# A change to a kernel

A Trainium2 kernel in raw Bass. Each change is traced through the code before it is run; then its result is given, and at the end why.

## The inputs

From the reference program:

~~~python
D_MODEL = 1024
BATCH = 1
SEQ = 256
DEPTH = 2
DEC_BATCH = 8
DEC_SEQ = 8
PAST_LEN = 2048
PAGE_SIZE = 128
N_PAIRS = DEPTH // 2
D_A = D_MODEL // 2
CONV_A = 31
D_INNER = D_MODEL
SSM_HEADDIM = 64
SSM_HEADS = D_INNER // SSM_HEADDIM
SSM_GROUPS = 2
SSM_STATE = 128
SSM_CONV = 4
CONV_DIM = D_INNER + 2 * SSM_GROUPS * SSM_STATE
SSD_CHUNK = 128
HEAD_DIM = 64
N_HEADS = (D_MODEL // 2) // HEAD_DIM
N_KV = 2
ROT_DIM = HEAD_DIM // 4
ROPE_THETA = 500000.0
IDX_HEADS = 4
IDX_DIM = 64
TOPK_MAX = 256
Q_BLOCK = 128
D_D = D_MODEL // 2
CONV_D = 3
D_FF = 2816
N_EXPERTS = 8
TOP_K = 2
EPS = 1e-6
NEG = -1e30
E_SPLIT = [D_A, D_A, D_INNER, CONV_DIM, SSM_HEADS]
O_SPLIT = [N_HEADS * HEAD_DIM, N_KV * HEAD_DIM, N_KV * HEAD_DIM, IDX_HEADS * IDX_DIM, IDX_DIM, IDX_HEADS, D_D, D_D, D_D]
E_IN = sum(E_SPLIT)
O_IN = sum(O_SPLIT)
E_MIX = D_A + D_INNER
O_MIX = N_HEADS * HEAD_DIM + D_D
kernel_name = 'hybrid_conformer_ssd_dsa_decoder_step'
F32 = jnp.float32
~~~

The reference program's inputs, by name, type and shape:

~~~text
x_prompt: float32 [1, 256, 1024]
x_sample: float32 [8, 8, 1024]
state_conv_a: float32 [1, 8, 30, 512]
state_ssm: float32 [1, 8, 16, 64, 128]
state_conv_b: float32 [1, 8, 3, 1536]
cache_k: float32 [1, 160, 128, 2, 64]
cache_v: float32 [1, 160, 128, 2, 64]
cache_kidx: float32 [1, 160, 128, 64]
state_conv_d: float32 [1, 8, 2, 512]
page_table: int32 [8, 16]
e_norm_mix: float32 [1, 1024]
e_w_in: float32 [1, 1024, 3600]
e_conv_a_w: float32 [1, 31, 512]
e_conv_a_b: float32 [1, 512]
e_ln_a_g: float32 [1, 512]
e_ln_a_b: float32 [1, 512]
e_conv_b_w: float32 [1, 4, 1536]
e_conv_b_b: float32 [1, 1536]
e_dt_bias: float32 [1, 16]
e_a_log: float32 [1, 16]
e_d_skip: float32 [1, 16]
e_ssm_norm: float32 [1, 1024]
e_w_out: float32 [1, 1536, 1024]
e_norm_ffn: float32 [1, 1024]
e_w_gate: float32 [1, 1024, 2816]
e_w_up: float32 [1, 1024, 2816]
e_w_down: float32 [1, 2816, 1024]
o_norm_mix: float32 [1, 1024]
o_w_in: float32 [1, 1024, 2628]
o_q_norm: float32 [1, 64]
o_k_norm: float32 [1, 64]
o_kidx_g: float32 [1, 64]
o_kidx_b: float32 [1, 64]
o_conv_d_w: float32 [1, 3, 512]
o_w_out: float32 [1, 1024, 1024]
o_norm_ffn: float32 [1, 1024]
o_w_router: float32 [1, 1024, 8]
o_b_router: float32 [1, 8]
o_we_gate: float32 [1, 8, 1024, 2816]
o_we_up: float32 [1, 8, 1024, 2816]
o_we_down: float32 [1, 8, 2816, 1024]
~~~

## The kernel

This version passes the check below. Parts that the changes do not touch are left out, as marked.

~~~python
from contextlib import ExitStack
import concourse.bass as bass
from concourse import mybir
from concourse.alu_op_type import AluOpType as ALU
F32 = mybir.dt.float32
I32 = mybir.dt.int32
U32 = mybir.dt.uint32
ACT = mybir.ActivationFunctionType
AX = mybir.AxisListType.X
ds = bass.ds
P = 128
D = 1024
KD = D // P
SEQ = 256
NB = 8
NT = 8
NS = NB * NT
T = SEQ + NS
TILES = [(0, 0, P), (1, P, P), (2, 2 * P, NS)]
DA = 512
CA = DA // P
WA = 31
XC = 12
WB = 4
NH = 16
HP = 64
NG = 2
NST = 128
DFF = 2816
FS = 256
NSTEP = DFF // FS
NE = 8
PAST = 2048
PAGE = 128
N_POOL = 160
NPG = PAST // PAGE
KEYS = PAST + NT
TOPP = 64
TOPS = 256
EPS = 1e-6
NEG = -1e30
TAKEN = -3e38
CAP = 128
NOVER = 2 * T // CAP - 1
NQ = 8
HD = 64
E_IN = 2 * DA + D + XC * P + NH
O_IN = 512 + 128 + 128 + 256 + 64 + 4 + 3 * DA
CONST = {}
_at = 0
for _n, _w in (("ident", 128), ("ones", 128), ("tri_p", 128), ("tri_s", 64), ("last_s", 64), ("mask_p", 128),
               ("mask_s", 64), ("causal", 512), ("new_ok", 8), ("new_neg", 8), ("cos", 24), ("sin", 24),
               ("batch", 8), ("slots", 128), ("half", 3), ("head_row", 16 * 128)):
    CONST[_n] = (_at, _w)
    _at += _w
NCONST = _at
def constants():
    import numpy as np
    c = np.zeros((P, NCONST), np.float32)
    def put(name, a):
        o, w = CONST[name]
        a = np.asarray(a, np.float32).reshape(a.shape[0], -1)
        c[:a.shape[0], o:o + a.shape[1]] = a
    i = np.arange(P)
    j = np.arange(NS)
    put("ident", np.eye(P))
    put("ones", np.ones((P, P)))
    put("tri_p", i[:, None] <= i[None, :])
# ... lines 69 to 91 left out
RING = 0
SLOT = 4096
STEP = 8 * FS * 2 + 2 * D
NSLOT = 4
TAIL = RING + 4 * SLOT
FIXED = RING + NSLOT * STEP
class Own:
    def __init__(self, eng, semaphore):
        self.eng, self.semaphore, self.n = eng, semaphore, 0
    def mark(self, ins):
        ins.then_inc(self.semaphore, 1)
        self.n += 1
    def wait(self, behind=0):
        if self.n > behind:
            self.eng.wait_ge(self.semaphore, self.n - behind)
    def link(self, ins):
        self.mark(ins)
        self.wait()
def step_program(nc, inp, out):
    with ExitStack() as ctx:
        arena = ctx.enter_context(nc.sbuf_tensor("arena", [P, 53000], F32))
        psum = ctx.enter_context(nc.psum_tensor("psum", [P, 8 * 512], F32))
        sems = {}
        def sem(name):
            if name not in sems:
                sems[name] = ctx.enter_context(nc.semaphore(name))
            return sems[name]
        where = [FIXED]
        def at(off, *dims):
            n = 1
            for d in dims:
                n *= d
            v = arena[:, off:off + n]
            if len(dims) == 2:
                v = v.rearrange("p (a b) -> p a b", a=dims[0])
            elif len(dims) == 3:
                v = v.rearrange("p (a b c) -> p a b c", a=dims[0], b=dims[1])
            elif len(dims) == 4:
                v = v.rearrange("p (a b c d) -> p a b c d", a=dims[0], b=dims[1], c=dims[2])
            return v
        def new(*dims):
            n = 1
            for d in dims:
                n *= d
            v = at(where[0], *dims)
            where[0] += n
            assert where[0] <= 53000, where[0]
            return v
        def bank(i, *dims):
            v = psum[:, 512 * i:512 * i + 512]
            if dims:
                n = 1
                for d in dims:
                    n *= d
                v = psum[:, 512 * i:512 * i + n]
                if len(dims) == 2:
                    v = v.rearrange("p (a b) -> p a b", a=dims[0])
                elif len(dims) == 3:
                    v = v.rearrange("p (a b c) -> p a b c", a=dims[0], b=dims[1])
            return v
        const = new(NCONST)
        K = {n: const[:, o:o + w] for n, (o, w) in CONST.items()}
        ident = K["ident"]
        ones = K["ones"]
        causal = K["causal"].rearrange("p (a b) -> p a b", a=2)
# ... lines 157 to 159 left out
        HEAD_ROW = FIXED + CONST["head_row"][0]
        x = new(3, D)
        HT = where[0]
# ... lines 163 to 176 left out
        FREE = where[0]
# ... lines 178 to 181 left out
        XBC = where[0]
        xbc_p = new(XC, WB - 1 + SEQ)
        xbc_s = new(XC, NB, WB - 1 + NT)
        Z = where[0]
        z = new(3, D)
        XT = where[0]
# ... lines 188 to 192 left out
        TMP = TAIL + XC * T + 3 * NG * NST
# ... lines 194 to 221 left out
        def slot(s):
            o = RING + s * STEP
            return at(o, KD, FS), at(o + KD * FS, KD, FS), at(o + 2 * KD * FS, 2, D)
# ... lines 225 to 231 left out
        WORK = where[0]
# ... lines 233 to 244 left out
        ZB = where[0]
# ... lines 246 to 253 left out
        tail_dp, tail_ds = at(ZB + 3 * 1092 + 3 * 4 * P, DA), at(ZB + 3 * 1092 + 3 * 4 * P + DA, DA)
        squares1 = at(ZB + 3 * 1092, 3, 640)
        din_t = at(ZB + 3 * 1092, CA, T)
        where[0] = ZB
        relu_s = [new(KEYS) for _ in range(2)]
        relu_p = at(ZB, 4, SEQ)
        sc_p = at(ZB + 4 * SEQ, 2, SEQ)
        kidx = [at(RING + 3 * 4096 + 1024 * i, NPG, HD) for i in range(2)]
        kidxT = [at(RING + 3 * 4096 + 2048 + 1024 * i, NPG // 2, P) for i in range(2)]
        B3 = ZB
        probs = at(B3, KEYS)
        k_pages = [at(B3 + KEYS, NPG, P), at(HEAD_ROW, NPG, P)]
        k_T = at(RING + 4 * SLOT, PAST)
        v_pages = [at(RING + 3 * 4096 + 2048 * i, NPG, P) for i in range(2)]
        probsT = at(HT, 17, P)
        probs_p = at(B3, 8, SEQ)
        probs_pT = at(HT, 8, 2, P)
        sel = at(FREE, 3, NE, CAP)
        moe_silu = at(FREE + 3 * NE * CAP, 2, CAP)
        moe_ff = at(FREE + 3 * NE * CAP + 2 * CAP, 4, CAP)
        MH = FREE + 3 * NE * CAP + 6 * CAP
        moe_h = at(MH, NE, KD, CAP)
        moe_y = at(MH, NE, D)
        xn3 = at(MH + NE * D, 3, D)
        selT = at(HT, NE, T)
        where[0] = MH + NE * D + 3 * D
        logits, routed, gate, rank = new(3, NE), new(3, NE), new(3, NE), new(3, NE)
        top, first, second = new(3, 8), new(3, NE), new(3, NE)
        top_i = new(3, 8).bitcast(U32)
        top_f = new(3, 8)
        counts, more, before = new(NE), [new(NE), new(NE)], new(NE)
        upto = [new(16), new(16)]
        over_e, over_at, over_rank = new(NOVER + 1), new(NOVER), new(3, 1)
        over_i = new(NOVER + 1).bitcast(I32)
        gap, e_gap, g_one, g_two = new(3), new(3), new(3), new(3)
        pieces1 = [(5, 512, 512), (0, 1024, 68), (1, 0, 512), (2, 1092, 512), (3, 2116, 512), (4, 1604, 512)]
        def piece1(p):
            return at(RING + p * SLOT, KD, 512)
        RSTD = [1, 6, 7, 10]
        ONCE = {
            "vector": ["dt_abs_ready", "dA_ready", "ua_centred", "ua_normed", "c_pad_ready", "dA_rows_ready",
                       "tok_cleared", "ki_centred", "din_free", "cd_last_ready", "conv_d_ready", "q_packed",
                       "sc_p_taken", "work_s_ready", "rep_ready", "bias_s_ready", "routed_ready", "gap_ready", "over_ready"
                       ],
            "scalar": ["dt_log_ready", "squares_ready", "decs_ready", "qk_squared", "ki_squared", "ws_ready",
                       "e_gap_ready"],
            "tensor": ["paramsT_mm", "dt_mm", "tails_mm", "mean_mm", "var_mm", "inter_mm", "dA_sum_mm", "stateT1_mm",
                       "wsT_mm", "isum_mm", "logits_mm", "rank_mm"],
        }
        done = {engine: 0 for engine in ONCE}
        def reached(name):
            for engine, names in ONCE.items():
                if name in names:
                    return sem(engine + "_reached"), names.index(name) + 1
        def reaches(name):
            for engine, names in ONCE.items():
                if name in names:
                    assert names[done[engine]] == name, name
                    done[engine] += 1
                    return sem(engine + "_reached"), 1
        def while_overflow(eng, body):
            eng.wait_ge(*reached("over_ready"))
            n = eng.value_load(over_i[0:1, NOVER:NOVER + 1], min_val=0, max_val=NOVER)
            with eng.Fori(0, NOVER) as w:
                with eng.If(w < n):
                    body(w)
# ... lines 320 to 326 left out
        def piece(n):
            return at(RING + (n % 4) * SLOT, 8, 512)
        @block.sync
        def _(sp):
# ... lines 331 to 342 left out
            def ff_step(names, e, j):
                g, u, dn = slot(j % NSLOT)
                for dst, name, rows_ in ((g, names[0], False), (u, names[1], False), (dn, names[2], True)):
                    w = inp[name][0] if e is None else inp[name][0, e]
                    if e is not None and not isinstance(e, int):
                        w = inp[name][0, ds(e, 1)]
                        src = (w[:, j * FS:(j + 1) * FS, :].rearrange("e (k p) n -> p (e k) n", p=P) if rows_ else
                               w[:, :, j * FS:(j + 1) * FS].rearrange("e (k p) n -> p (e k) n", p=P))
                    else:
                        src = (w[j * FS:(j + 1) * FS, :].rearrange("(k p) n -> p k n", p=P) if rows_ else
                               w[:, j * FS:(j + 1) * FS].rearrange("(k p) n -> p k n", p=P))
                    sp.dma_start(dst, src).then_inc(sem(f"weights{j % NSLOT}"), 16)
# ... lines 355 to 365 left out
            for b in range(NB):
                if b >= 2:
                    sp.wait_ge(sem("kidxT_mm"), 2 * (b - 1))
                with sp.Fori(0, NPG) as j:
                    page = sp.value_load(pages.bitcast(I32)[0:1, ds(j + b * NPG, 1)], min_val=0, max_val=N_POOL - 1)
                    sp.dma_start(kidx[b % 2][:, ds(j, 1), :], inp["cache_kidx"][0, ds(page, 1)].rearrange("a p d -> p a d")
                                 ).then_inc(sem(f"kidx{b % 2}"), 16)
            def w_out1(h, p):
                w = inp["o_w_out"][0, :, 512 * h:512 * h + 512]
                dst = piece1(p)
                for g in range(2):
                    sp.dma_start(dst[64 * g:64 * g + 64, 0:4, :],
                                 w[256 * g:256 * g + 256, :].rearrange("(r d) n -> d r n", d=HD)).then_inc(sem(f"out{h}"), 16)
                sp.dma_start(dst[:, 4:8, :], w[512:, :].rearrange("(k p) n -> p k n", p=P)).then_inc(sem(f"out{h}"), 16)
# ... lines 380 to 387 left out
            for b in range(NB):
# ... lines 389 to 391 left out
                with sp.Fori(0, NPG) as j:
                    page = sp.value_load(pages.bitcast(I32)[0:1, ds(j + b * NPG, 1)], min_val=0, max_val=N_POOL - 1)
                    sp.dma_start(k_pages[b % 2][:, ds(j, 1), :],
                                 inp["cache_k"][0, ds(page, 1)].rearrange("a p g d -> p a (g d)")
                                 ).then_inc(sem(f"kidx{b % 2}"), 16)
                    sp.dma_start(v_pages[b % 2][:, ds(j, 1), :],
                                 inp["cache_v"][0, ds(page, 1)].rearrange("a p g d -> p a (g d)")
                                 ).then_inc(sem(f"v_in{b % 2}"), 16)
            sp.wait_ge(sem("pv_mm"), NB)
# ... lines 401 to 416 left out
            def overflow(w):
                e = sp.value_load(over_i[0:1, ds(w, 1)], min_val=0, max_val=NE - 1)
                sp.wait_ge(sem("moe_down_mm"), w + NE)
                for j in range(NSTEP):
                    if j >= NSLOT:
                        sp.wait_ge(sem("ff_used"), w * NSTEP + NE * NSTEP + NSTEP + j - 3)
                    ff_step(moe_w, e, j)
# ... lines 424 to 426 left out
            def load(dst, src, signal):
                pool.dma_start(dst, src).then_inc(sem(signal), 16)
# ... lines 429 to 448 left out
            def rsqrt(dst, src, n, count):
                pool.wait_ge(sem("ms_ready"), count)
                pool.tensor_tensor(dst, src, K["half"][:, 0:1].to_broadcast([P, n]) if n > 3 else K["half"][:, 0:n],
                                   ALU.pow).then_inc(sem("rstd_ready"), 1)
# ... lines 453 to 511 left out
        def _(act):
            own = Own(act, sem("act_step"))
            def norm(k, xn=xn):
                for i, t0, n in TILES:
                    act.activation(xn[0:n, i, :], x[0:n, i, :], ACT.Square,
                                   accum_out=ss[0:n, i:i + 1]).then_inc(sem("ss_ready"), 1)
            def copy(dst, src, signal):
                act.activation(dst, src, ACT.Copy).then_inc(sem(signal), 1)
            act.wait_ge(sem("x_in"), 48)
            act.wait_ge(sem("cleared"), 2)
# ... lines 522 to 617 left out
            def silu(dst, src, gate_mm, done, value):
                act.wait_ge(sem(gate_mm), value)
                act.activation(dst, src, ACT.Silu).then_inc(sem(done), 1)
# ... lines 621 to 643 left out
            copy(v_tok, tok[:, :, 640:768], "v_ready")
            act.activation(w_idx, tok[:, :, 1088:1092], ACT.Copy,
                           scale=4 ** -0.5 * HD ** -0.5).then_inc(sem("v_ready"), 1)
            for g in range(9):
# ... lines 648 to 681 left out
            act.wait_ge(*reached("wsT_mm"))
            act.activation(ws, bank(7, 2, NS), ACT.Copy).then_inc(*reaches("ws_ready"))
            for i in range(2):
                act.wait_ge(sem("nmx_p_ready"), i + 1)
# ... lines 686 to 700 left out
                if b % 2:
                    q = b // 2
                    act.wait_ge(sem("nmx_ready"), q + 1)
                    if q:
                        act.wait_ge(sem("pt_mm"), 5 * q)
                    act.activation(probs, psum[:, 0:KEYS], ACT.Exp, bias=nmx[:, 0:1], scale=HD ** -0.5,
                                   accum_out=sums[:, 0:1]).then_inc(sem("exp_ready"), 1)
                    for g in range(5):
                        act.wait_ge(sem("pt_mm"), 5 * q + g + 1)
                        if q:
                            act.wait_ge(sem("pv_mm"), 2 * q)
                        if g < 4:
                            copy(probsT[:, 4 * g:4 * g + 4, :], bank(5 + g % 2, 4, P), "pt_ready")
                        else:
                            copy(probsT[0:NT, 16, :], bank(5)[0:NT, 0:P], "pt_ready")
            act.wait_ge(sem("x_ready"), 18)
            norm(3, xn3)
            act.wait_ge(*reached("gap_ready"))
            act.activation(e_gap, gap, ACT.Exp).then_inc(*reaches("e_gap_ready"))
            for e in range(NE):
                act.wait_ge(sem("selT_mm"), e + 1)
                copy(selT[:, e, :], bank(4 + e % 2)[:, 0:T], "selT_ready")
            def expert(n, y_out):
                for m in range(2 * NSTEP):
                    act.wait_ge(sem("ff_ready"), n * 2 * NSTEP + 2 * NSTEP + m - 1)
                    silu(moe_silu[:, m % 2, :], bank(2 + 2 * (m % 2))[:, 0:CAP], "ff_gate_mm", "ff_silu",
                         n * 2 * NSTEP + 2 * NSTEP + m + 1)
                act.wait_ge(sem("moe_down_mm"), n + 1)
                act.activation(y_out, bank(1).unsqueeze(1), ACT.Copy).then_inc(sem("moe_y1"), 1)
            with act.Fori(0, NE) as e:
                expert(e, moe_y[:, ds(e, 1), 512:1024])
            def overflow(w):
                n = w + NE
                act.wait_ge(sem("selT_mm"), n + 1)
                copy(selT[:, 0, :], bank(4)[:, 0:T], "selT_ready")
                expert(n, moe_y[:, 1:2, 512:1024])
            while_overflow(act, overflow)
        @block.tensor
        def _(pe):
            def mm(dst, w, m, start, stop):
                return pe.matmul(dst, w, m, start=start, stop=stop)
            def norm(k, xn=xn):
                for i, t0, n in TILES:
                    pe.wait_ge(sem("xn_ready"), 3 * k + i + 1)
                    for g in range(2):
                        for c in range(4):
                            ins = pe.transpose(bank(2 * i + g, 4, n)[:, c, :],
                                               xn[0:n, i, (4 * g + c) * P:(4 * g + c + 1) * P], ident[0:n, 0:n])
                        ins.then_inc(sem("xnT_mm"), 1)
            pe.wait_ge(sem("const_in"), 16)
            pe.wait_ge(sem("params_in"), 16 * 12)
            for c in range(CA):
                pe.transpose(bank(6)[:, 37 * c:37 * c + 37], param_rows[0:37, c * P:(c + 1) * P], ident[0:37, 0:37])
            for c in range(XC):
                pe.transpose(bank(6)[:, 148 + 5 * c:153 + 5 * c], param_rows[0:5, 512 + c * P:512 + (c + 1) * P],
                             ident[0:5, 0:5])
            for c in range(KD):
                ins = pe.transpose(bank(6)[:, 208 + 5 * c:213 + 5 * c],
                                   param_rows[0:5, 2048 + c * P:2048 + (c + 1) * P], ident[0:5, 0:5])
            ins.then_inc(*reaches("paramsT_mm"))
            pe.wait_ge(sem("states_in"), 48)
            for c in range(XC):
                ins = pe.transpose(bank(7)[:, 24 * c:24 * c + 24], state_b[0:24, c * P:(c + 1) * P], ident[0:24, 0:24])
            ins.then_inc(sem("stateT_mm"), 1)
            pe.wait_ge(sem("params_ready"), 3)
            pe.wait_ge(sem("halo_ready"), 1)
            for h in range(2):
                for c in range(CA):
                    ins = pe.transpose(bank(6 + h)[:, 120 * c:120 * c + 120], state_a[0:120, h, c * P:(c + 1) * P],
                                       ident[0:120, 0:120])
                ins.then_inc(sem("stateT_mm"), 1)
            norm(0)
            pe.wait_ge(sem("hT_ready"), 6)
            pe.wait_ge(sem("halo_ready"), 9)
            def arrived(n):
                pe.wait_ge(sem(f"piece{n % 4}"), 16 * (n // 4 + 1))
# ... lines 777 to 814 left out
            for c in range(CA):
                cc = slice(c * P, (c + 1) * P)
                pe.transpose(bank(3)[0:64, cc], u_last[:, c, :], ident)
                pe.transpose(bank(4)[0:30, cc], u_p[:, c, 256:286], ident)
            for c in range(XC):
                cc = slice((c % 4) * P, (c % 4 + 1) * P)
                pe.transpose(bank(5 + c // 4)[0:3, cc], xbc_p[:, c, 256:259], ident)
                ins = pe.transpose(bank(c // 4)[0:24, cc], xbc_last[:, c, :], ident)
            ins.then_inc(*reaches("tails_mm"))
            pe.wait_ge(sem("ua_ready"), CA)
# ... lines 825 to 833 left out
            for g in range(9):
# ... lines 835 to 838 left out
                for c in range(4 if k < 2 else 2):
                    ins = pe.transpose(bank([5, 6, 7, 0, 1, 2][g % 6])[0:n, c * P:(c + 1) * P],
                                       xbcT[:, 4 * k + c, t0:t0 + n], ident)
                ins.then_inc(sem("xT_mm"), 1)
            pe.wait_ge(sem("x_tok_ready"), 9)
            pe.wait_ge(*reached("dA_ready"))
            pe.wait_ge(*reached("ua_normed"))
            for i, t0, n in TILES:
# ... lines 847 to 862 left out
                for q in range(4):
                    v = bank(2 + q, 4, n)[0:n]
                    for h in range(4):
                        pe.matmul(v[:, h, :], head_row[0:16, 4 * q + h, 0:n], cumT[0:16, 0:n], start=(h == 0),
                                  stop=False, skip_group_check=True)
                    ins = pe.matmul(v, ident[0:n, 0:n], mask.unsqueeze(1).to_broadcast([n, 4, n]), start=False,
                                    stop=True, skip_group_check=True)
                    ins.then_inc(sem("arow_mm"), 1)
# ... lines 871 to 888 left out
                if i == 1:
                    pe.wait_ge(sem("p_state_ready"), 4)
                    for g in range(2):
                        for c in range(4):
                            ins = pe.transpose(bank(4 + g, 4, P)[:, c, :], p_state[:, (4 * g + c) * P:(4 * g + c + 1) * P], ident)
                        ins.then_inc(sem("p_ssmT_mm"), 1)
                if i == 2:
# ... lines 896 to 901 left out
                    for b in range(NB):
                        pe.wait_ge(sem(f"h_old{b % 2}"), 16 * (b // 2 + 1))
                        for g in range(2):
# ... lines 905 to 908 left out
                            for c in range(4):
                                ins = pe.transpose(bank(4 + g, 4, P)[:, c, :], h_old[b % 2][:, 4 * g + c, :], ident)
                            ins.then_inc(sem("h_oldT_mm"), 1)
                        pe.wait_ge(*reached("c_pad_ready"))
# ... lines 913 to 947 left out
            for m in range(2 * NSTEP + 1):
                if m < 2 * NSTEP:
# ... lines 950 to 953 left out
                    for w, b_, signal in ((g, 6, "ff_gate_mm"), (u, 7, "ff_up_mm")):
                        if m:
                            pe.wait_ge(sem("ff_silu" if b_ == 6 else "ff_ready"), m)
                        for k in range(KD):
                            ins = mm(bank(b_)[:, 0:T], w[:, k, q * P:(q + 1) * P], hT[:, k, :], k == 0, k == KD - 1)
# ... lines 959 to 983 left out
            for (p, c0, nc_), b0, signal in zip(pieces1[3:], (0, 4, 0), ("din_mm", "cg_mm", "bg_mm")):
# ... lines 985 to 995 left out
                if signal == "din_mm":
                    pe.wait_ge(sem("tok_ready"), 8)
                    pe.wait_ge(sem("rot_ready"), 3)
                    for g in range(9):
# ... lines 1000 to 1003 left out
                        for r in range(4 if k < 2 else 2):
                            src = (q_tok[0:n, i, r, :] if k == 0 else qi_tok[0:n, i, r, :] if k == 1 else
                                   tok[0:n, i, 512:640] if r == 0 else ki_tok[0:n, i, :])
                            ins = pe.transpose(bank(4 + k)[:, r * n:(r + 1) * n], src, ident[0:n, 0:n])
                        ins.then_inc(sem("rotT_mm"), 1)
            pe.wait_ge(sem("cd_ready"), 2 * CA)
            for c in range(CA):
                ins = pe.transpose(bank(7)[0:2, c * P:(c + 1) * P], cd_p[:, c, SEQ:SEQ + 2], ident)
            ins.then_inc(sem("tails1_mm"), 1)
            pe.wait_ge(*reached("cd_last_ready"))
            for c in range(CA):
                ins = pe.transpose(bank(4)[0:16, c * P:(c + 1) * P], cd_last[:, c, :], ident)
            ins.then_inc(sem("tails1_mm"), 1)
            pe.wait_ge(*reached("conv_d_ready"))
# ... lines 1018 to 1025 left out
            for b in range(NB):
                pe.wait_ge(sem(f"kidx{b % 2}"), 16 * NPG * (b // 2 + 1))
                for g in range(2):
                    if b:
                        pe.wait_ge(sem("kidxT_ready"), 2 * b - 1 + g)
                    for c in range(4):
                        j = 8 * g + 2 * c
                        ins = pe.transpose(bank(5 + g, 4, P)[:, c, :],
                                           kidx[b % 2][:, j:j + 2, :].rearrange("p a b -> p (a b)"), ident)
                    ins.then_inc(sem("kidxT_mm"), 1)
                pe.wait_ge(sem("kidxT_ready"), 2 * b + 2)
# ... lines 1037 to 1046 left out
            for g in range(2):
                ins = pe.transpose(bank(7)[:, NS * g:NS * g + NS], rep[0:NS, g, :], ident[0:NS, 0:NS])
            ins.then_inc(*reaches("wsT_mm"))
            pe.wait_ge(*reached("ws_ready"))
# ... lines 1051 to 1057 left out
            for i in range(2):
# ... lines 1059 to 1066 left out
                for q in range(4):
                    if 4 * i + q >= 2:
                        pe.wait_ge(sem("pt_prompt_ready"), 4 * i + q - 1)
                    for h in range(2 * q, 2 * q + 2):
                        for kc in range(2):
                            ins = pe.transpose(bank(4 + q % 2, 2, 2, P)[:, h % 2, kc, :], probs_p[:, h, kc * P:(kc + 1) * P], ident)
                    ins.then_inc(sem("pt_prompt_mm"), 1)
                pe.wait_ge(sem("pt_prompt_ready"), 4 * i + 4)
# ... lines 1075 to 1083 left out
            for b in range(NB):
                q = b // 2
                pe.wait_ge(sem(f"kidx{b % 2}"), 16 * NPG * (NB // 2 + b // 2 + 1))
                for g in range(4):
# ... lines 1088 to 1092 left out
                    for c in range(4):
                        ins = pe.transpose(bank(5 + g % 2, 4, P)[:, c, :], k_pages[b % 2][:, 4 * g + c, :], ident)
                    ins.then_inc(sem("kT_mm"), 1)
                if b % 2 == 0 and b:
# ... lines 1097 to 1104 left out
                if b % 2:
# ... lines 1106 to 1112 left out
                    for g in range(5):
                        if g >= 2:
                            pe.wait_ge(sem("pt_ready"), 5 * q + g - 1)
                        for c in range(4 if g < 4 else 1):
                            w = P if g < 4 else NT
                            k0 = (4 * g + c) * P
                            ins = pe.transpose(bank(5 + g % 2)[0:w, c * P:(c + 1) * P], probs[:, k0:k0 + w], ident)
                        ins.then_inc(sem("pt_mm"), 1)
                    pe.wait_ge(sem("pt_ready"), 5 * q + 5)
# ... lines 1122 to 1134 left out
            for h, p in ((0, 5), (1, 4)):
                pe.wait_ge(sem(f"out{h}"), 48)
                for i, t0, n in TILES:
                    for k in range(KD):
                        ins = mm(bank(3 * h + i)[0:n, :], mix1T[:, k, t0:t0 + n], piece1(p)[:, k, :], k == 0, k == KD - 1)
                    ins.then_inc(sem("out1_mm"), 1)
            norm(3, xn3)
            pe.wait_ge(sem("hT_ready"), 24)
            for i, t0, n in TILES:
                for k in range(KD):
                    ins = mm(bank(6)[0:n, NE * i:NE * i + NE], hT[:, k, t0:t0 + n], w_router[:, k, :], k == 0, k == KD - 1)
            ins.then_inc(*reaches("logits_mm"))
            pe.wait_ge(*reached("routed_ready"))
            for i, t0, n in TILES:
                for j in range(i + 1):
                    nj = TILES[j][2]
                    ins = mm(bank(7)[0:n, NE * i:NE * i + NE], (ones if j < i else K["tri_p"])[0:nj, 0:n],
                             routed[0:nj, j, :], j == 0, j == i)
            for j in range(3):
                nj = TILES[j][2]
                ins = mm(bank(7)[:, 3 * NE:4 * NE], ones[0:nj, :], routed[0:nj, j, :], j == 0, j == 2)
            ins.then_inc(*reaches("rank_mm"))
            def gather(n, e, banks_):
                pe.wait_ge(sem("sel_ready"), 3 * n + 3)
                for g in range(2):
                    for c in range(4):
                        for i, t0, rows_ in TILES:
                            ins = mm(bank(banks_ + g, 4, P)[:, c, :], xn3[0:rows_, i, (4 * g + c) * P:(4 * g + c + 1) * P],
                                     sel[0:rows_, i, e, :], i == 0, i == 2)
                    ins.then_inc(sem("moe_h_mm"), 1)
            def turn_sel(n, e, b_):
                pe.wait_ge(sem("gated_ready"), 3 * n + 3)
                for i, t0, rows_ in TILES:
                    ins = pe.transpose(bank(b_)[:, t0:t0 + rows_], sel[0:rows_, i, e, :], ident[0:rows_, 0:rows_])
                ins.then_inc(sem("selT_mm"), 1)
            def back(experts):
                for i, t0, rows_ in TILES:
                    for h in range(2):
                        for q, (e, at_) in enumerate(experts):
                            ins = mm(bank(2 + 2 * i + h)[0:rows_, :], selT[:, e, t0:t0 + rows_],
                                     moe_y[:, at_, 512 * h:512 * h + 512], q == 0, q == len(experts) - 1)
                        ins.then_inc(sem("back_mm"), 1)
            for e in range(NE):
                if e >= 2:
                    pe.wait_ge(sem("moe_h_ready"), 2 * e - 2)
                gather(e, e, 2 * (e % 2))
            for e in range(NE):
                if e >= 2:
                    pe.wait_ge(sem("selT_ready"), e - 1)
                turn_sel(e, e, 4 + e % 2)
            pe.wait_ge(sem("moe_h_ready"), 2 * NE)
            pe.wait_ge(sem("selT_ready"), NE)
            def expert(n, h_in):
                for m in range(2 * NSTEP + 1):
                    if m < 2 * NSTEP:
                        j, q = m // 2, m % 2
                        g, u, dn = slot(j % NSLOT)
                        loads = 3 if j % NSLOT < 3 else 2
                        if q == 0:
                            pe.wait_ge(sem(f"weights{j % NSLOT}"), n * (48 * loads) + 48 * (loads + j // NSLOT + 1))
                        if m >= 2:
                            pe.wait_ge(sem("ff_ready"), n * 2 * NSTEP + 2 * NSTEP + m - 1)
                        for w, b_, signal in ((g, 2 + 2 * q, "ff_gate_mm"), (u, 3 + 2 * q, "ff_up_mm")):
                            for k in range(KD):
                                ins = mm(bank(b_)[:, 0:CAP], w[:, k, q * P:(q + 1) * P],
                                         h_in(k), k == 0, k == KD - 1)
                            ins.then_inc(sem(signal), 1)
                    if m:
                        c = m - 1
                        dn = slot((c // 2) % NSLOT)[2]
                        pe.wait_ge(sem("ff_ready"), n * 2 * NSTEP + 2 * NSTEP + m)
                        for h in range(2):
                            ins = mm(bank(h)[0:CAP, :], moe_ff[:, c % 4, :], dn[:, c % 2, 512 * h:512 * h + 512],
                                     c == 0, c == 2 * NSTEP - 1)
                            if c % 2 and h == 1 and c < 2 * NSTEP - 1:
                                ins.then_inc(sem("ff_used"), 1)
                            elif c == 2 * NSTEP - 1:
                                ins.then_inc(sem("moe_down_mm" if h == 1 else "ff_used"), 1)
            with pe.Fori(0, NE) as e:
                expert(e, lambda k: moe_h[:, ds(e, 1), k, :].rearrange("p a b -> p (a b)"))
            pe.wait_ge(sem("moe_y0"), NE)
            pe.wait_ge(sem("moe_y1"), NE)
            back([(e, e) for e in range(NE)])
            def overflow(w):
                n = w + NE
                pe.wait_ge(sem("y_out_ready"), 6 * w + 6)
                gather(n, 0, 2)
                turn_sel(n, 0, 4)
                pe.wait_ge(sem("moe_h_ready"), 2 * n + 2)
                pe.wait_ge(sem("selT_ready"), n + 1)
                expert(n, lambda k: moe_h[:, 0, k, :])
                pe.wait_ge(sem("moe_y0"), n + 1)
                pe.wait_ge(sem("moe_y1"), n + 1)
                back([(0, 1)])
            while_overflow(pe, overflow)
        @block.vector
        def _(dve):
# ... lines 1232 to 1271 left out
            def tokens(a, c):
                return a[:, c, 0:SEQ], a[:, c, SEQ:T].rearrange("p (b t) -> p b t", b=NB)
# ... lines 1274 to 1297 left out
                def per_head(a):
                    return a[0:n].unsqueeze(2).to_broadcast([n, NH, HP])
# ... lines 1300 to 1395 left out
            def residual(first_bank, order, mm_signal, done):
                for q, (i, h) in enumerate(order):
                    n = TILES[i][2]
                    if mm_signal:
                        dve.wait_ge(sem(mm_signal), q + 1)
                    v = x[0:n, i, 512 * h:512 * h + 512]
                    dve.tensor_tensor(v, v, bank(first_bank + q)[0:n, :], ALU.add).then_inc(sem(done), 1)
# ... lines 1403 to 1482 left out
            for g in range(2):
                dve.tensor_tensor(rep[0:NS, g, :].rearrange("p (b h t) -> p b h t", b=4, h=4),
                                  ident[0:NS, 32 * g:32 * g + 32].rearrange("p (b t) -> p b t", b=4).unsqueeze(2).to_broadcast([NS, 4, 4, 8]),
                                  w_idx[0:NS, 2, :].unsqueeze(1).unsqueeze(3).to_broadcast([NS, 4, 4, 8]), ALU.mult
                                  ).then_inc(sem("wsT_ready"), 1)
            def choose(work, count):
                for _ in range(count // 8):
                    own.link(dve.max(best[0:work.shape[0]], work))
                    own.link(dve.match_replace(work, best[0:work.shape[0]], work, TAKEN))
# ... lines 1492 to 1500 left out
            for i in range(2):
                choose(sc_p[:, i, :], TOPP)
            own.link(dve.tensor_scalar(bias_p, sc_p, -2e38, NEG, ALU.is_gt, ALU.mult))
            dve.tensor_tensor(bias_p, bias_p, causal, ALU.min).then_inc(*reaches("sc_p_taken"))
            dve.wait_ge(*reached("sc_p_taken"))
# ... lines 1506 to 1525 left out
            dve.tensor_copy(rep[0:NS].rearrange("p q (b g t) -> p (q b) g t", b=2, g=8),
                            ident[0:NS, 0:NS].rearrange("p (b t) -> p b t", b=NB).unsqueeze(2).to_broadcast([NS, NB, 8, NT])
                            ).then_inc(*reaches("rep_ready"))
            dve.wait_ge(*reached("work_s_ready"))
            choose(work_s[0:NS, :], TOPS)
            dve.tensor_scalar(work_s[0:NS, :], work_s[0:NS, :], -2e38, NEG, ALU.is_gt, ALU.mult).then_inc(*reaches("bias_s_ready"))
            for q in range(NB // 2):
                dve.wait_ge(sem("masked_mm"), q + 1)
# ... lines 1534 to 1545 left out
            residual(0, [(i, h) for h in range(2) for i in range(3)], "out1_mm", "x_ready")
            norm(3, vecD[:, :, 4], xn3)
            for a in (logits, routed, gate, rank):
                own.mark(dve.memset(a.rearrange("p a b -> p (a b)"), 0.0))
# ... lines 1550 to 1563 left out
            for i in range(3):
                for k, a in ((0, first), (1, second)):
                    own.mark(dve.tensor_scalar(a[:, i, :], K["slots"][:, 0:NE], top_f[:, i, k:k + 1], None, ALU.is_equal))
            own.wait()
            own.mark(dve.tensor_tensor(routed[:, 0:2], first[:, 0:2], second[:, 0:2], ALU.add))
            dve.tensor_tensor(routed[0:NS, 2], first[0:NS, 2], second[0:NS, 2], ALU.add).then_inc(*reaches("routed_ready"))
            dve.tensor_tensor(gap, top[:, :, 1], top[:, :, 0], ALU.subtract).then_inc(*reaches("gap_ready"))
            dve.wait_ge(*reached("e_gap_ready"))
            own.link(dve.tensor_scalar(g_one, e_gap, 1.0, None, ALU.add))
            own.link(dve.reciprocal(g_one, g_one))
            own.link(dve.tensor_tensor(g_two, g_one, e_gap, ALU.mult))
            own.mark(dve.tensor_tensor(first, first, g_one.unsqueeze(2).to_broadcast([P, 3, NE]), ALU.mult))
            own.mark(dve.tensor_tensor(second, second, g_two.unsqueeze(2).to_broadcast([P, 3, NE]), ALU.mult))
            own.wait()
            own.link(dve.tensor_tensor(gate, first, second, ALU.add))
            dve.wait_ge(*reached("rank_mm"))
            own.mark(dve.tensor_scalar(rank[:, 0:2], bank(7)[:, 0:16].rearrange("p (a b) -> p a b", a=2), -1.0, None, ALU.add))
            own.mark(dve.tensor_scalar(rank[0:NS, 2], bank(7)[0:NS, 16:24], -1.0, None, ALU.add))
            own.wait()
            own.link(dve.tensor_copy(counts, bank(7)[:, 3 * NE:4 * NE]))
            own.mark(dve.tensor_scalar(more[0], counts, float(CAP), None, ALU.is_gt))
            own.mark(dve.tensor_scalar(more[1], counts, 2.0 * CAP, None, ALU.is_gt))
            own.mark(dve.memset(upto[0][:, 0:8], 0.0))
            own.mark(dve.memset(upto[1][:, 0:8], 0.0))
            own.wait()
            own.link(dve.tensor_tensor(more[0], more[0], more[1], ALU.add))
            own.link(dve.tensor_copy(upto[0][:, 8:16], more[0]))
            for k, shift in enumerate((1, 2, 4)):
                own.link(dve.tensor_tensor(upto[(k + 1) % 2][:, 8:16], upto[k % 2][:, 8:16],
                                           upto[k % 2][:, 8 - shift:16 - shift], ALU.add))
            total = upto[1][:, 8:16]
            for w in range(NOVER):
                own.mark(dve.tensor_scalar(before, total, float(w), 0.0, ALU.is_le, ALU.add, accum_out=over_e[:, w:w + 1]))
                own.wait()
                own.mark(dve.tensor_tensor(before, before, more[0], ALU.mult))
                own.wait()
                own.link(dve.reduce_sum(over_at[:, w:w + 1], before, AX))
                own.link(dve.tensor_scalar(over_at[:, w:w + 1], over_at[:, w:w + 1], -float(CAP), float(CAP * (w + 1)),
                                           ALU.mult, ALU.add))
            own.link(dve.tensor_copy(over_e[:, NOVER:NOVER + 1], total[:, 7:8]))
            dve.tensor_copy(over_i, over_e).then_inc(*reaches("over_ready"))
            def slots(rank_of, weight, e, done):
                for i, t0, n in TILES:
                    dve.tensor_scalar(sel[0:n, i, e, :], K["slots"][0:n, 0:CAP], rank_of(i)[0:n], weight(i)[0:n],
                                      ALU.is_equal, ALU.mult).then_inc(sem(done), 1)
            def column(a, e):
                return lambda i: a[:, i, e:e + 1] if isinstance(e, int) else a[:, i, ds(e, 1)]
            def slot_features(n, e, banks_):
                for g in range(2):
                    dve.wait_ge(sem("moe_h_mm"), 2 * n + g + 1)
                    dve.tensor_tensor(moe_h[:, e, 4 * g:4 * g + 4, :], bank(banks_ + g, 4, P)[:, :, 0:CAP],
                                      vecD[:, 4 * g:4 * g + 4, 4:5].to_broadcast([P, 4, CAP]), ALU.mult
                                      ).then_inc(sem("moe_h_ready"), 1)
            def expert(n, y_out):
                for m in range(2 * NSTEP):
                    dve.wait_ge(sem("ff_up_mm"), n * 2 * NSTEP + 2 * NSTEP + m + 1)
                    dve.wait_ge(sem("ff_silu"), n * 2 * NSTEP + 2 * NSTEP + m + 1)
                    dve.tensor_tensor(moe_ff[:, m % 4, :], moe_silu[:, m % 2, :], bank(3 + 2 * (m % 2))[:, 0:CAP],
                                      ALU.mult).then_inc(sem("ff_ready"), 1)
                dve.wait_ge(sem("moe_down_mm"), n + 1)
                dve.tensor_copy(y_out, bank(0).unsqueeze(1)).then_inc(sem("moe_y0"), 1)
            for e in range(NE):
                slots(column(rank, e), column(routed, e), e, "sel_ready")
            for e in range(NE):
                slot_features(e, e, 2 * (e % 2))
            for e in range(NE):
                slots(column(rank, e), column(gate, e), e, "gated_ready")
            with dve.Fori(0, NE) as e:
                expert(e, moe_y[:, ds(e, 1), 0:512])
            order = [(i, h) for i in range(3) for h in range(2)]
            residual(2, order, "back_mm", "y_out_ready")
            def overflow(w):
                n = w + NE
                e = dve.value_load(over_i[0:1, ds(w, 1)], min_val=0, max_val=NE - 1)
                dve.tensor_tensor(over_rank, rank[:, :, ds(e, 1)], over_at[:, ds(w, 1)].unsqueeze(1).to_broadcast([P, 3, 1]),
                                  ALU.subtract).then_inc(sem("over_step"), 1)
                dve.wait_ge(sem("over_step"), w + 1)
                slots(lambda i: over_rank[:, i, :], column(routed, e), 0, "sel_ready")
                slot_features(n, 0, 2)
                slots(lambda i: over_rank[:, i, :], column(gate, e), 0, "gated_ready")
                expert(n, moe_y[:, 1:2, 0:512])
                for q, (i, h) in enumerate(order):
                    rows_ = TILES[i][2]
                    dve.wait_ge(sem("back_mm"), 6 * w + 7 + q)
                    v = x[0:rows_, i, 512 * h:512 * h + 512]
                    ins = dve.tensor_tensor(v, v, bank(2 + q)[0:rows_, :], ALU.add)
                    ins.then_inc(sem("y_out_ready"), 1)
            while_overflow(dve, overflow)
INS = ['x_prompt', 'x_sample', 'state_conv_a', 'state_ssm', 'state_conv_b', 'cache_k', 'cache_v', 'cache_kidx',
       'state_conv_d', 'page_table', 'e_norm_mix', 'e_w_in', 'e_conv_a_w', 'e_conv_a_b', 'e_ln_a_g', 'e_ln_a_b',
       'e_conv_b_w', 'e_conv_b_b', 'e_dt_bias', 'e_a_log', 'e_d_skip', 'e_ssm_norm', 'e_w_out', 'e_norm_ffn',
       'e_w_gate', 'e_w_up', 'e_w_down', 'o_norm_mix', 'o_w_in', 'o_q_norm', 'o_k_norm', 'o_kidx_g', 'o_kidx_b',
       'o_conv_d_w', 'o_w_out', 'o_norm_ffn', 'o_w_router', 'o_b_router', 'o_we_gate', 'o_we_up', 'o_we_down']
OUTS = [("y_prompt", (1, SEQ, D)), ("y_sample", (NB, NT, D)), ("p_conv_a", (1, 1, WA - 1, DA)),
        ("p_ssm", (1, 1, NH, HP, NST)), ("p_conv_b", (1, 1, WB - 1, XC * P)), ("p_k", (1, 1, SEQ, 2, HD)),
        ("p_v", (1, 1, SEQ, 2, HD)), ("p_kidx", (1, 1, SEQ, HD)), ("p_conv_d", (1, 1, 2, DA)),
        ("s_conv_a", (1, NB, WA - 1, DA)), ("s_ssm", (1, NB, NH, HP, NST)), ("s_conv_b", (1, NB, WB - 1, XC * P)),
        ("s_k", (1, NB, NT, 2, HD)), ("s_v", (1, NB, NT, 2, HD)), ("s_kidx", (1, NB, NT, HD)),
        ("s_conv_d", (1, NB, 2, DA))]
def kernel(**inputs):
    import numpy as np
    from concourse import bacc
# ... lines 1666 to 1670 left out
    inp = {n: nc.dram_tensor(n, a.shape, mybir.dt.from_np(a.dtype), kind="ExternalInput").ap()
           for n, a in arrays.items()}
    out = {n: nc.dram_tensor(n, s, F32, kind="ExternalOutput").ap() for n, s in OUTS}
# ... lines 1674 to 1677 left out
~~~

## The check

Each version is built for the chip and then run in the instruction-level simulator with its race detector on. The run must end, and the outputs must be finite and agree with the reference within bounds. A version can fail by a data race, a semaphore race, a deadlock, NaN or inf, wrong values, a read of memory that it has not written, or a refusal by the build. The simulator fills memory that was never written with NaN and refuses most reads of bytes that still belong to an earlier tile. The race detector takes semaphore waits and drains, with what follows from them, as order. Queue order serves between TensorE's matmuls and transposes, except in the row-tile case below; on another engine it does not order a compute instruction's write after an earlier compute instruction's read, whatever the distance. It also counts as data races, when nothing orders them, two engines on one PSUM bank and 32-partition quadrant, reads included; two matmuls from different row tiles of one tiling mode into one bank and quadrant; and two Pool instructions in which different Q7 cores both read or both write the same 16 partitions, the cores being counted from each operand's start partition. A wait on an engine's compute instruction covers its earlier compute instructions. Most reads of SBUF or PSUM bytes last written under another tensor's name are refused, padding included.

## Change 1, to the kernel above

~~~diff
--- before.py
+++ after.py
@@ -40,8 +40,9 @@
 EPS = 1e-6
 NEG = -1e30
 TAKEN = -3e38
-CAP = 128
-NOVER = 2 * T // CAP - 1
+CAP = 104
+NBLOCK = -(-T // CAP)
+NOVER = (2 * T - 1) // CAP
 NQ = 8
 HD = 64
 E_IN = 2 * DA + D + XC * P + NH
@@ -272,7 +273,7 @@
         moe_silu = at(FREE + 3 * NE * CAP, 2, CAP)
         moe_ff = at(FREE + 3 * NE * CAP + 2 * CAP, 4, CAP)
         MH = FREE + 3 * NE * CAP + 6 * CAP
-        moe_h = at(MH, NE, KD, CAP)
+        moe_h = at(MH, NE, KD, P)[:, :, :, 0:CAP]
         moe_y = at(MH, NE, D)
         xn3 = at(MH + NE * D, 3, D)
         selT = at(HT, NE, T)
@@ -281,7 +282,7 @@
         top, first, second = new(3, 8), new(3, NE), new(3, NE)
         top_i = new(3, 8).bitcast(U32)
         top_f = new(3, 8)
-        counts, more, before = new(NE), [new(NE), new(NE)], new(NE)
+        counts, more, before = new(NE), [new(NE) for _ in range(NBLOCK - 1)], new(NE)
         upto = [new(16), new(16)]
         over_e, over_at, over_rank = new(NOVER + 1), new(NOVER), new(3, 1)
         over_i = new(NOVER + 1).bitcast(I32)
@@ -719,21 +720,21 @@
             act.activation(e_gap, gap, ACT.Exp).then_inc(*reaches("e_gap_ready"))
             for e in range(NE):
                 act.wait_ge(sem("selT_mm"), e + 1)
-                copy(selT[:, e, :], bank(4 + e % 2)[:, 0:T], "selT_ready")
+                copy(selT[0:CAP, e, :], bank(4 + e % 2)[0:CAP, 0:T], "selT_ready")
             def expert(n, y_out):
                 for m in range(2 * NSTEP):
                     act.wait_ge(sem("ff_ready"), n * 2 * NSTEP + 2 * NSTEP + m - 1)
                     silu(moe_silu[:, m % 2, :], bank(2 + 2 * (m % 2))[:, 0:CAP], "ff_gate_mm", "ff_silu",
                          n * 2 * NSTEP + 2 * NSTEP + m + 1)
                 act.wait_ge(sem("moe_down_mm"), n + 1)
-                act.activation(y_out, bank(1).unsqueeze(1), ACT.Copy).then_inc(sem("moe_y1"), 1)
+                act.activation(y_out, bank(1)[0:CAP].unsqueeze(1), ACT.Copy).then_inc(sem("moe_y1"), 1)
             with act.Fori(0, NE) as e:
-                expert(e, moe_y[:, ds(e, 1), 512:1024])
+                expert(e, moe_y[0:CAP, ds(e, 1), 512:1024])
             def overflow(w):
                 n = w + NE
                 act.wait_ge(sem("selT_mm"), n + 1)
-                copy(selT[:, 0, :], bank(4)[:, 0:T], "selT_ready")
-                expert(n, moe_y[:, 1:2, 512:1024])
+                copy(selT[0:CAP, 0, :], bank(4)[0:CAP, 0:T], "selT_ready")
+                expert(n, moe_y[0:CAP, 1:2, 512:1024])
             while_overflow(act, overflow)
         @block.tensor
         def _(pe):
@@ -1159,20 +1160,20 @@
                 for g in range(2):
                     for c in range(4):
                         for i, t0, rows_ in TILES:
-                            ins = mm(bank(banks_ + g, 4, P)[:, c, :], xn3[0:rows_, i, (4 * g + c) * P:(4 * g + c + 1) * P],
+                            ins = mm(bank(banks_ + g, 4, P)[:, c, 0:CAP], xn3[0:rows_, i, (4 * g + c) * P:(4 * g + c + 1) * P],
                                      sel[0:rows_, i, e, :], i == 0, i == 2)
                     ins.then_inc(sem("moe_h_mm"), 1)
             def turn_sel(n, e, b_):
                 pe.wait_ge(sem("gated_ready"), 3 * n + 3)
                 for i, t0, rows_ in TILES:
-                    ins = pe.transpose(bank(b_)[:, t0:t0 + rows_], sel[0:rows_, i, e, :], ident[0:rows_, 0:rows_])
+                    ins = pe.transpose(bank(b_)[0:CAP, t0:t0 + rows_], sel[0:rows_, i, e, :], ident[0:rows_, 0:rows_])
                 ins.then_inc(sem("selT_mm"), 1)
             def back(experts):
                 for i, t0, rows_ in TILES:
                     for h in range(2):
                         for q, (e, at_) in enumerate(experts):
-                            ins = mm(bank(2 + 2 * i + h)[0:rows_, :], selT[:, e, t0:t0 + rows_],
-                                     moe_y[:, at_, 512 * h:512 * h + 512], q == 0, q == len(experts) - 1)
+                            ins = mm(bank(2 + 2 * i + h)[0:rows_, :], selT[0:CAP, e, t0:t0 + rows_],
+                                     moe_y[0:CAP, at_, 512 * h:512 * h + 512], q == 0, q == len(experts) - 1)
                         ins.then_inc(sem("back_mm"), 1)
             for e in range(NE):
                 if e >= 2:
@@ -1582,11 +1583,13 @@
             own.wait()
             own.link(dve.tensor_copy(counts, bank(7)[:, 3 * NE:4 * NE]))
             own.mark(dve.tensor_scalar(more[0], counts, float(CAP), None, ALU.is_gt))
-            own.mark(dve.tensor_scalar(more[1], counts, 2.0 * CAP, None, ALU.is_gt))
+            for k in range(2, NBLOCK):
+                own.mark(dve.tensor_scalar(more[k - 1], counts, float(k * CAP), None, ALU.is_gt))
             own.mark(dve.memset(upto[0][:, 0:8], 0.0))
             own.mark(dve.memset(upto[1][:, 0:8], 0.0))
             own.wait()
-            own.link(dve.tensor_tensor(more[0], more[0], more[1], ALU.add))
+            for k in range(2, NBLOCK):
+                own.link(dve.tensor_tensor(more[0], more[0], more[k - 1], ALU.add))
             own.link(dve.tensor_copy(upto[0][:, 8:16], more[0]))
             for k, shift in enumerate((1, 2, 4)):
                 own.link(dve.tensor_tensor(upto[(k + 1) % 2][:, 8:16], upto[k % 2][:, 8:16],
@@ -1621,7 +1624,7 @@
                     dve.tensor_tensor(moe_ff[:, m % 4, :], moe_silu[:, m % 2, :], bank(3 + 2 * (m % 2))[:, 0:CAP],
                                       ALU.mult).then_inc(sem("ff_ready"), 1)
                 dve.wait_ge(sem("moe_down_mm"), n + 1)
-                dve.tensor_copy(y_out, bank(0).unsqueeze(1)).then_inc(sem("moe_y0"), 1)
+                dve.tensor_copy(y_out, bank(0)[0:CAP].unsqueeze(1)).then_inc(sem("moe_y0"), 1)
             for e in range(NE):
                 slots(column(rank, e), column(routed, e), e, "sel_ready")
             for e in range(NE):
@@ -1629,7 +1632,7 @@
             for e in range(NE):
                 slots(column(rank, e), column(gate, e), e, "gated_ready")
             with dve.Fori(0, NE) as e:
-                expert(e, moe_y[:, ds(e, 1), 0:512])
+                expert(e, moe_y[0:CAP, ds(e, 1), 0:512])
             order = [(i, h) for i in range(3) for h in range(2)]
             residual(2, order, "back_mm", "y_out_ready")
             def overflow(w):
@@ -1641,7 +1644,7 @@
                 slots(lambda i: over_rank[:, i, :], column(routed, e), 0, "sel_ready")
                 slot_features(n, 0, 2)
                 slots(lambda i: over_rank[:, i, :], column(gate, e), 0, "gated_ready")
-                expert(n, moe_y[:, 1:2, 0:512])
+                expert(n, moe_y[0:CAP, 1:2, 0:512])
                 for q, (i, h) in enumerate(order):
                     rows_ = TILES[i][2]
                     dve.wait_ge(sem("back_mm"), 6 * w + 7 + q)
~~~

### Trace

1. Hunks in order.
 - Constants: `CAP` 128 to 104; new `NBLOCK`; `NOVER` redefined.
 - `moe_h` keeps a row pitch of `P` and shows 104 columns. `sel`, `moe_silu`, `moe_ff`, `MH`, `xn3` and the small router tiles move through `CAP`.
 - `more` becomes a list of `NBLOCK - 1` tiles; `over_e`, `over_at` and `over_i` change length.
 - Scalar queue: `selT` copies and `moe_y` writes are cut to partitions 0:CAP (banks 4, 5 and 1).
 - Tensor queue: `gather` output is cut to 104 columns, `turn_sel` output to 104 partitions, `back` to a contraction of 104.
 - Vector queue: the `more` comparisons and sums become loops; `moe_y` writes from bank 0 are cut to 0:CAP.

2. Constants. T = 256 + 64 = 320, so `NBLOCK = -(-320 // 104)` = 4 and `NOVER = 639 // 104` = 6; the old value was 640 // 128 - 1 = 4. An expert holding c tokens needs ceil(c/104) - 1 extra blocks. With 640 assignments and at most 320 per expert, two experts at 320 need 3 + 3 = 6. In general the sum of floor((c-1)/104) is at most 639/104, hence 6. The loop bound and `max_val=NOVER` cover every routing.

3. Layout, as offsets from FREE. `sel` occupies 0 to 2496, `moe_silu` to 2704, `moe_ff` to 3120 = MH. `moe_h` and `moe_y` occupy 3120 to 11312, `xn3` 11312 to 14384, and the small tiles a few hundred words after that. The old `xn3` ended at 15104, so the new footprint is inside the old one and the arena assertion only gains room. Words 11312 to 12031 now receive `xn3`, earlier than the old `moe_h` writes there. Could something still read them? The scalar queue waits for `x_ready` 18 before `norm(3, xn3)`, and the last six of those increments come from a residual that waits for `out1_mm`. The printed tensor work before it is therefore complete. Any outgoing DMA from those words is among left-out lines.

4. Would a tight `moe_h` have broken the alias with `moe_y`? Expert e of `moe_h` spans KD * P = 1024 words, as does expert e of `moe_y`. Writing result e lands only on the inputs of expert e, already consumed: both writers wait for `moe_down_mm` at n+1, which the last down matmul raises. On the tensor queue matmuls complete in program order. For e = 0, 4 and 7 the spans are MH, MH+4096 and MH+7168 onward. The retained pitch closes this.

5. Is the view legal? `moe_h[:, ds(e, 1), k, :].rearrange("p a b -> p (a b)")` merges a dimension of size 1 and step 1024 with 104 elements of step 1. Formerly it merged size 1, step 1024 with 128 elements; those steps did not chain either, and with size 1 the outer step is never taken. The overflow path uses `moe_h[:, 0, k, :]`, a plain 104-element row.

6. `gather`. Stationary `xn3[0:rows_, ..]` is rows by 128, moving `sel[0:rows_, i, e, :]` is rows by 104, and output is 128 by 104 at columns 128c to 128c+103. Four groups share a bank, but each finishes i = 0, 1, 2 before the next starts, so clearing the bank's bits at a start harms no open group (the Trainium skill, PSUM page). `slot_features` reads `[:, :, 0:CAP]`, exactly the written columns, and writes the same 104 in `moe_h`. The gap columns 104:127 are read by no matmul.

7. Expert pass. Gate and up outputs are 128 by 104 in banks 2 to 5; `moe_silu[:, m % 2, :]` and `moe_ff[:, m % 4, :]` are 104 wide. At m = 0, 11 and 21 the `moe_ff` slots are 0, 3 and 1, with waits unchanged. The down matmul has M = 104 and writes `bank(h)[0:CAP, :]`. The old drains `bank(0).unsqueeze(1)` and `bank(1).unsqueeze(1)` would have read partitions 104:127 that no down matmul writes; both now carry `[0:CAP]`. Destinations are [104, 1, 512], matching. The start partition is 0.

8. `turn_sel` and `back`. Transposing rows by 104 gives 104 by rows, now written to `bank(b_)[0:CAP, ..]`. Columns 0:128, 128:256 and 256:320 fill 0:T, all that the copy reads. `back` contracts `selT[0:CAP]` with `moe_y[0:CAP]`, both 104 partitions, both written. Could partitions 104:127 of `moe_y` still holding `moe_h` leak into the sum? The contraction stops at 104 on both operands.

9. Are all slot columns written? `slots` compares `K["slots"][0:n, 0:CAP]`, and the constant is 128 wide, so 104 fit. Each `sel[0:n, i, e, :]` is fully written, and readers use only those n rows. The 0:64 limit of tile 2 is kept by `rows_`.

10. `more` chain. `range(2, 4)` gives thresholds 208 and 312 in `more[1]` and `more[2]`; `more[0]` has 104. `own.wait()` covers all of them. The two sums into `more[0]` use `own.link`, each waiting for its increment, so the read after write is ordered. A count of 320 gives 3; a count of 104 gives 0 because the comparison is strict.

11. Block addressing. The scan over shifts 1, 2, 4 still ends in `upto[1]`. For counts of 320 in experts 0 and 1, totals are 3 then 6. At w = 0, `over_e` = 0 and the offset is 104. At w = 3, `over_e` = 1, S = 3, and the offset is -312 + 416 = 104. At w = 5 it is -312 + 624 = 312, covering ranks 312 to 319. All w = 0..5 fit `over_at` of 6; `over_e` has 7 and its count sits at index 6, where `while_overflow` loads it. Conversion writes all of `over_i`.

12. Semaphores in overflow trips. At w = 0, n = 8: `gather` waits `sel_ready` 27, reached by 24 + 3. At w = 5, n = 13: 42 = 24 + 18. `back_mm` 6w + 7 + q at w = 5, q = 5 is 42 = 6 + 36. `moe_y0` and `moe_y1` reach n + 1. No wait contains `CAP`. Every printed overflow body uses the same n, so a false branch skips matching work. The tail of the sync queue and the output stores are partly left out.

13. Engine overlap. Scalar drains bank 1 and vector drains bank 0, separate banks; both wait for `moe_down_mm`. The next expert's first down matmul waits for `ff_ready`, a vector increment after its bank 0 drain. For bank 1, that increment also needs a scalar silu behind the drain. The same-queue read is covered because a wait on an engine's compute instruction covers its earlier compute instructions.

14. Weighing: no fault appears in the printed lines. The riskiest new access is the drain of `moe_y` and its use in `back`, closed by `[0:CAP]` on both contraction operands. The residual risk is the earlier use of words 11312 to 12031, whose former owners are partly left out. The forecast is that the version passes.

Verdict before the run: it passes the check (chance of passing: 88 in 100).

### Result

The version passed the check.

## Why change 1 passed

A near version failed with a data race:

~~~text
RaceCondition: Single-core race (core 0)
READ(arena) without proper synchronization with prior op WRITE(arena) which is Activation instruction #372, but this READ is only synchronized with Activation instructions through #371.
Prior Instruction I-2145 : ACT Activation out=[dt.float32@arena_set:R[Activation_tmp_2143][[53000, 104], [1, 512]]] in=[dt.float32@psum_set+512:[[4096, 104], [1, 512]], 0, 1, 0] func=ActivationFunctionType.Copy  update:S[moe_y1]++1
[cut]
~~~

From that version to this one:

~~~diff
--- before.py
+++ after.py
@@ -274,5 +274,5 @@
         moe_ff = at(FREE + 3 * NE * CAP + 2 * CAP, 4, CAP)
         MH = FREE + 3 * NE * CAP + 6 * CAP
-        moe_h = at(MH, NE, KD, CAP)
+        moe_h = at(MH, NE, KD, P)[:, :, :, 0:CAP]
         moe_y = at(MH, NE, D)
         xn3 = at(MH + NE * D, 3, D)
~~~

`moe_h` and `moe_y` share `MH`, and results overwrite expert inputs in place. With experts taken in ascending order, this is safe only if `moe_y` has no more words per expert than `moe_h`; otherwise a result reaches the next expert's inputs. `moe_y = at(MH, NE, D)` gives 1024. The old `CAP` of 128 gave 8 × 128 = 1024; `at(MH, NE, KD, P)[:, :, :, 0:CAP]` keeps 1024 with 104 columns visible. Result e then overwrites only expert e's inputs, and both writers first wait for `moe_down_mm` at n + 1.

The near version used `at(MH, NE, KD, CAP)`, a pitch of 832. Expert 1's inputs began at MH + 832, while the scalar half of result 0 covers MH + 512 to MH + 1023, so 192 words overlap.

Its message names a Copy from the bank at `psum_set+512`, 104 partitions by 512, raising `moe_y1`: the drain into `moe_y`. The read is likely a tensor gate or up matmul of the next expert. Tensor waits for `moe_y1` only after the loop; its last `ff_ready` wait covers the final silu, likely #371, but not the drain, #372. The code's aliasing decides the overlap; the checker's message reports the missing order. The same lines leave that order missing on a chip too (not run).

The trace in hindsight. Step 4 decided it: it asked about a tight `moe_h`, matched 1024 words against 1024, and found the `moe_down_mm` wait that protects the alias. Step 14 ranks the partition cuts as the riskiest access, whereas the near version's run shows the pitch failing; step 4 had already closed that. Step 3's doubt over the former owners of words 11312 to 12031 rested on left-out lines; the pass settles it for the simulator, as it does for the partly left-out sync tail in step 12.

To carry over. When a tile size shrinks in a buffer that another view overwrites slot by slot, recompute both views' words per slot: an in-place overwrite protected only by "this slot was consumed", in ascending slot order, needs a written pitch no larger than the read pitch.
